# A change to a kernel

A Trainium2 kernel in Tile. Each change is traced through the code before it is run; then its result is given, and at the end why.

## The inputs

From the reference program:

~~~python
D_MODEL = 2048
BATCH = 1
SEQ = 256
DEPTH = 2
N_MIXERS = 2
HEAD_DIM = 128
ROPE_THETA = 10000.0
NORM_EPS = 1e-6
D_FF = 4 * D_MODEL
Q_BLOCK = 128
NEG = -1e30
BIG = 1e30
NSA_HEADS = D_MODEL // HEAD_DIM
NSA_KV_HEADS = 4
NSA_GROUP = NSA_HEADS // NSA_KV_HEADS
CMP_BLOCK = 32
CMP_STRIDE = 16
CMP_HIDDEN = 2 * HEAD_DIM
SLC_BLOCK = 64
SLC_TOPN = 16
SLC_QCHUNK = 64
WIN = 512
NSA_IN = NSA_HEADS * HEAD_DIM + 6 * NSA_KV_HEADS * HEAD_DIM + 3 * NSA_HEADS
DIFF_HEADS = D_MODEL // (2 * HEAD_DIM)
DIFF_IN = 3 * DIFF_HEADS * 2 * HEAD_DIM
kernel_name = "hybrid_nsa_diffattn_sqrelu_adaln"
_drawn_inputs = setup_inputs
def setup_inputs(seed: int = 0) -> dict:
    key = jax.random.key(seed)
    ks = jax.random.split(key, 24)
    f32 = jnp.float32
    D, L = D_MODEL, DEPTH
    n_nsa = (DEPTH + 1) // 2
    n_diff = DEPTH // 2
    def nrm(k, shape, s):
        return jax.random.normal(k, shape, f32) * s
    x = nrm(ks[0], (BATCH, SEQ, D), 1.0)
    c = nrm(ks[1], (BATCH, D), 1.0)
    positions = (jax.random.randint(ks[2], (BATCH, 1), 0, 1024, dtype=jnp.int32)
                 + jnp.arange(SEQ, dtype=jnp.int32)[None, :])
    return {
        "x": x,
        "c": c,
        "positions": positions,
        "ada_w": nrm(ks[3], (L, D, 6 * D), 0.5 * D ** -0.5),
        "ada_b": nrm(ks[4], (L, 6 * D), 0.01),
        "attn_norm_g": 1.0 + nrm(ks[5], (L, D), 0.02),
        "mlp_norm_g": 1.0 + nrm(ks[6], (L, D), 0.02),
        "mlp_w1": nrm(ks[7], (L, D, D_FF), D ** -0.5),
        "mlp_w2": nrm(ks[8], (L, D_FF, D), D_FF ** -0.5),
        "nsa_w_in": nrm(ks[9], (n_nsa, D, NSA_IN), D ** -0.5),
        "nsa_w_out": nrm(ks[10], (n_nsa, NSA_HEADS * HEAD_DIM, D), (NSA_HEADS * HEAD_DIM) ** -0.5),
        "nsa_q_norm": 1.0 + nrm(ks[11], (n_nsa, HEAD_DIM), 0.02),
        "nsa_k_norm": 1.0 + nrm(ks[12], (n_nsa, 3, HEAD_DIM), 0.02),
        "nsa_cmp_pos": nrm(ks[13], (n_nsa, 2, CMP_BLOCK, HEAD_DIM), 0.1),
        "nsa_cmp_w1": nrm(ks[14], (n_nsa, 2, CMP_BLOCK, HEAD_DIM, CMP_HIDDEN), (CMP_BLOCK * HEAD_DIM) ** -0.5),
        "nsa_cmp_w2": nrm(ks[15], (n_nsa, 2, CMP_HIDDEN, HEAD_DIM), CMP_HIDDEN ** -0.5),
        "diff_w_in": nrm(ks[16], (n_diff, D, DIFF_IN), D ** -0.5),
        "diff_w_out": nrm(ks[17], (n_diff, DIFF_HEADS * 2 * HEAD_DIM, D), (DIFF_HEADS * 2 * HEAD_DIM) ** -0.5),
        "diff_q_norm": 1.0 + nrm(ks[18], (n_diff, HEAD_DIM), 0.02),
        "diff_k_norm": 1.0 + nrm(ks[19], (n_diff, HEAD_DIM), 0.02),
        "diff_lambda": nrm(ks[20], (n_diff, 4, HEAD_DIM), 0.1),
        "diff_sub_norm": 1.0 + nrm(ks[21], (n_diff, 2 * HEAD_DIM), 0.02),
    }
def setup_inputs(seed=0):
    import zlib
    import numpy as np
    out = dict(_drawn_inputs(seed))
    spreads = {}
    factors = {'attn_norm_g': 8.0,
     'mlp_norm_g': 4.423,
     'nsa_q_norm': 8.0,
     'nsa_k_norm': 8.0,
     'nsa_cmp_pos': 6.113,
     'diff_q_norm': 8.0,
     'diff_k_norm': 8.0,
     'diff_sub_norm': 8.0}
    for name, (base, spread) in spreads.items():
        noise = np.random.default_rng([zlib.crc32(name.encode()), seed]).standard_normal(out[name].shape)
        drawn = base * np.exp(spread * noise) if base else spread * noise
        out[name] = __import__('jax').numpy.asarray(drawn.astype(out[name].dtype))
    for name, factor in factors.items():
        out[name] = (out[name] * factor).astype(out[name].dtype)
    return out
~~~

## The kernel

This version passes the check below.

~~~python
import math
from contextlib import ExitStack
import numpy as np
import concourse.bacc as bacc
import concourse.bass as bass
import concourse.tile as tile
from concourse import mybir
from concourse.bass_utils import run_bass_kernel_spmd
F32 = mybir.dt.float32
F32R = mybir.dt.float32r
BF16 = mybir.dt.bfloat16
I32 = mybir.dt.int32
AF = mybir.ActivationFunctionType
ALU = mybir.AluOpType
PSUM = bass.MemoryType.PSUM
P = 128
T = 256
TT = T // P
D = 2048
KT = D // P
DFF = 8192
DEPTH = 2
TW = T + 2
HP_OFF = 0
ZR = 1
ZE = 5
TOFF = 100
TOFF2 = 0
TOFF3 = 0
AOFF = 150
PMA = ((0, 1), (0, 2), (1, 1))
RA, RB, RC = 1.1, 1.0, 1.6
DR = 1.0
MR0 = 0.4
MR1 = 0.3
CR = (0, 0, 1, 1, 1)
PS_MM, PS_SD, PS_SC = 4, 1, 3
NEARLY = 2
PEK = [k for k in range(16) if k % 8 not in (2, 5, 7)]
ACT_SET = "natural_log_exp_and_others"
DH = 128
HALF = DH // 2
EPS = 1e-6
THETA = 10000.0
NEG = -1e30
HEADS = 16
GROUPS = 4
CMP_BLOCK = 32
CMP_STRIDE = 16
NCMP = (T - CMP_BLOCK) // CMP_STRIDE + 1
LAM_INIT = 0.8 - 0.6 * math.exp(-0.3 * 1)
GATE_PAD = 128
WS_COLS = 3 * 512 + GATE_PAD
NVEC = 6 * KT
SM_C = 0
SM_B = SM_C + KT
SM_AG = SM_B + DEPTH * NVEC
SM_MG = SM_AG + DEPTH * KT
SM_POS = SM_MG + DEPTH * KT
SM_SUB = SM_POS + 2 * CMP_BLOCK
SM_N = SM_SUB + 2
ROW_Q, ROW_KC, ROW_KS, ROW_KW, ROW_DQ, ROW_DK, ROW_LAM = 0, 1, 2, 3, 4, 5, 6
CO_ID, CO_INV, CO_RM, CO_M0 = 0, 128, 192, 193
CO_N = CO_M0 + 288
def build(nc, a):
    with tile.TileContext(nc) as tc, ExitStack() as ctx:
        emit(ctx, tc, nc, a)
def emit(ctx, tc, nc, a):
    pool = lambda name, **kw: ctx.enter_context(tc.tile_pool(name=name, **kw))
    cst = pool("cst", bufs=1)
    xp = pool("xp", bufs=1)
    actp = pool("actp", bufs=8)
    rawp = pool("rawp", bufs=5)
    adap = pool("adap", bufs=3)
    whp = pool("whp", bufs=3)
    wlp = pool("wlp", bufs=3)
    kvp = pool("kvp", bufs=1)
    sm = pool("sm", bufs=2)
    wkp = pool("wkp", bufs=1)
    mmp = pool("mmp", bufs=PS_MM, space=PSUM)
    sdp = pool("sdp", bufs=PS_SD, space=PSUM)
    scp = pool("scp", bufs=PS_SC, space=PSUM) if PS_SC else sdp
    V, S, G, TE = nc.vector, nc.scalar, nc.gpsimd, nc.tensor
    def act(out, in_, func=AF.Copy, **kw):
        return S.activation(out=out, in_=in_, func=func, **kw)
    def tt(out, in0, in1, op):
        V.tensor_tensor(out=out, in0=in0, in1=in1, op=op)
    def stt(out, in0, scalar, in1, op0, op1, **kw):
        V.scalar_tensor_tensor(out, in0, scalar, in1, op0=op0, op1=op1, **kw)
    def ts(out, in0, s1, s2, op0, op1=None):
        if op1 is None:
            V.tensor_scalar(out, in0, s1, None, op0=op0)
        else:
            V.tensor_scalar(out, in0, s1, s2, op0=op0, op1=op1)
    def sd(name):
        return sdp.tile([P, 512], F32, tag="sd", name=name)
    def sc(name):
        return scp.tile([P, 512], F32, tag="sc" if PS_SC else "sd", name=name)
    smallT = cst.tile([P, SM_N], F32, name="smallT")
    nc.sync.dma_start(smallT, a["smallT"])
    co = cst.tile([P, CO_M0], F32, name="co")
    nc.sync.dma_start(co, a["consts"][:, :CO_M0])
    posi = cst.tile([P, 3], I32, name="posi")
    xT = xp.tile([P, KT, T], F32, name="xT")
    for q in range(4):
        nc.sync.dma_start(xT[:, q * 4:(q + 1) * 4, :], a["xT"][:, q * 4:(q + 1) * 4, :])
    ident = co[:, CO_ID:CO_ID + P]
    ones = cst.tile([P, P], F32, name="ones")
    V.memset(ones, 1.0)
    nhalf = cst.tile([P, 8], F32, name="nhalf")
    V.memset(nhalf, -0.5)
    rowmask = co[:16, CO_RM:CO_RM + 1]
    S.preload_act_table_set(ACT_SET)
    cbc = cst.tile([P, D], F32, name="cbc")
    cs = cst.tile([P, KT], F32, name="cs")
    cT = smallT[:, SM_C:SM_C + KT]
    act(cs, cT, AF.Exp, scale=-1.0)
    ts(cs, cs, 1.0, None, ALU.add)
    V.reciprocal(cs, cs)
    tt(cs, cs, cT, ALU.mult)
    for q in range(4):
        ps = sc("cps")
        dg = wkp.tile([P, 4, P], F32, tag="PT", name="dg", bufs=2)
        tt(dg, ident.unsqueeze(1).to_broadcast([P, 4, P]),
           cs[:, q * 4:q * 4 + 4].unsqueeze(2).to_broadcast([P, 4, P]), ALU.mult)
        TE.matmul(ps, ones, dg.rearrange("p a b -> p (a b)"), start=True, stop=True)
        act(cbc[:, q * 512:(q + 1) * 512], ps)
    adaacc = {}
    mod = cst.tile([P, DEPTH, 6, KT], F32, name="mod")
    bT = smallT[:, SM_B:SM_B + DEPTH * NVEC].rearrange("p (l v) -> p l v", l=DEPTH)
    last_load = [None]
    def acc_tile(l, vec):
        if (l, vec) not in adaacc:
            adaacc[l, vec] = sm.tile([P, KT, 2], F32, tag="adaacc", name="adaacc", bufs=3)
        return adaacc[l, vec]
    def ada_tile(l, vec, kt):
        e = vec * KT + kt
        for j in range(2):
            r = adap.tile([P, 1024], F32, tag="ada", name="adaraw")
            if last_load[0] is not None:
                with tc.issue_after(last_load[0]):
                    nc.sync.dma_start(r, a["adaT"][l, e, j])
            else:
                nc.sync.dma_start(r, a["adaT"][l, e, j])
            acc = acc_tile(l, vec)[:, kt, j:j + 1]
            with tc.high_priority(offset=-AOFF if (l, vec) > (0, 1) else 0):
                stt(r, r, 1.0, cbc[:, j * 1024:(j + 1) * 1024], ALU.mult, ALU.mult, accum_out=acc)
    def ada_pe(kt):
        ps = sc("adps")
        r = actp.tile([P, KT, P], F32, tag="act", name="adapw")
        nc.sync.dma_start(r, a["adaP"][PEK.index(kt)])
        for k in range(KT):
            TE.matmul(ps[:, :P], r[:, k, :], cs[:, k:k + 1].to_broadcast([P, P]),
                      start=(k == 0), stop=(k == KT - 1))
        ts(mod[:, 0, 0, kt:kt + 1], ps[:, 0:1], bT[:, 0, kt:kt + 1], None, ALU.add)
    def ada_one(l, vec, kt):
        e = vec * KT + kt
        ac = acc_tile(l, vec)
        stt(mod[:, l, vec, kt:kt + 1], ac[:, kt, 0:1], bT[:, l, e:e + 1], ac[:, kt, 1:2], ALU.add, ALU.add)
    def ada_vec(l, vec):
        e = vec * KT
        m = mod[:, l, vec, :]
        tt(m, acc_tile(l, vec)[:, :, 0], acc_tile(l, vec)[:, :, 1], ALU.add)
        tt(m, m, bT[:, l, e:e + KT], ALU.add)
    ada_q = []
    for l in range(DEPTH):
        for vec in range(6):
            if (l, vec) in ((0, 0), (0, 1)):
                continue
            for kt in range(KT):
                ada_q.append((l, vec, kt))
    ada_pos = [0]
    ada_credit = [0.0]
    def ada_step(rate):
        ada_credit[0] += rate
        while ada_credit[0] >= 1.0 - 1e-9 and ada_pos[0] < len(ada_q):
            l, vec, kt = ada_q[ada_pos[0]]
            ada_tile(l, vec, kt)
            ada_pos[0] += 1
            ada_credit[0] -= 1.0
            if kt == KT - 1:
                ada_vec(l, vec)
    def ada_until(l, vec):
        while ada_pos[0] < len(ada_q) and ada_q[ada_pos[0]][:2] <= (l, vec):
            ada_credit[0] = 0.0
            ada_step(1.0)
    def split(raw, n=1024):
        with tc.high_priority(offset=HP_OFF):
            return split_(raw, n)
    def split_(raw, n=1024):
        H = whp.tile([P, 1024], F32R, tag="wh", name="wH")
        L = wlp.tile([P, 1024], F32R, tag="wl", name="wL")
        act(H[:, :n], raw[:, :n])
        tt(L[:, :n], raw[:, :n], H[:, :n].bitcast(F32), ALU.subtract)
        return H, L
    def load(src, n=1024):
        raw = rawp.tile([P, 1024], F32, tag="raw", name="raw")
        with tc.high_priority(offset=HP_OFF):
            last_load[0] = nc.sync.dma_start(raw[:, :n], src).ins
        return raw
    def act_tile(name):
        return actp.tile([P, 2, 4, TW], F32R, tag="act", name=name)
    def xs_mm(ps, tiles, kt, t, H, L, off, n, first, last):
        at = tiles[kt // 4]
        xh = at[:, 0, kt % 4, t * P:(t + 1) * P]
        xl = at[:, 1, kt % 4, t * P:(t + 1) * P]
        TE.matmul(ps, xh, H[:, off:off + n], start=first, stop=False)
        TE.matmul(ps, xh, L[:, off:off + n], start=False, stop=False)
        TE.matmul(ps, xl, H[:, off:off + n], start=False, stop=last)
    def ws_mm(ps, tiles, kt, H, L, off, first, last, w=T):
        at = tiles[kt // 4]
        xh = at[:, 0, kt % 4, :w]
        xl = at[:, 1, kt % 4, :w]
        TE.matmul(ps, H[:, off:off + P], xh, start=first, stop=False)
        TE.matmul(ps, H[:, off:off + P], xl, start=False, stop=False)
        TE.matmul(ps, L[:, off:off + P], xh, start=False, stop=last)
    def mm_tile(name):
        return mmp.tile([P, 512], F32, tag="mm", name=name)
    def xs_group(name, srcs, tiles, rate, extra=None):
        ps = [mm_tile(f"{name}{t}") for t in range(TT)]
        for u in range(4):
            for hf in range(2):
                H, L = split(load(srcs(u)[hf]))
                for j in range(2):
                    kt = u * 4 + hf * 2 + j
                    for t in range(TT):
                        xs_mm(ps[t], tiles, kt, t, H, L, j * 512, 512, kt == 0, kt == KT - 1)
            ada_step(rate)
            if extra is not None:
                extra(u)
        return ps
    def ws_part(ps, srcs, tiles, rate, us):
        for u in us:
            for hf in range(2):
                H, L = split(load(srcs(u)[hf]))
                for j in range(2):
                    kt = u * 4 + hf * 2 + j
                    for n in range(4):
                        ws_mm(ps[n // 2][:, (n % 2) * T:(n % 2 + 1) * T], tiles, kt, H, L,
                              j * 512 + n * P, kt == 0 and n % 2 == 0, kt == KT - 1 and n % 2 == 1)
            ada_step(rate)
    def ws_group(name, srcs, tiles, rate):
        ps = [mm_tile(f"{name}{t}") for t in range(2)]
        ws_part(ps, srcs, tiles, rate, range(4))
        return ps
    def rstd_of(ps, t):
        v, r = t[:, 1, :], t[:, 2, :]
        ts(v, ps[:, :T], 1.0 / D, EPS, ALU.mult, ALU.add)
        y = sm.tile([P, T], F32, tag="nsq", name="ny", bufs=4)
        act(y, v, AF.Ln)
        act(y, y, AF.Exp, scale=-0.5)
        u = sm.tile([P, T], F32, tag="nsq", name="nu", bufs=4)
        stt(u, y, -0.5, v, ALU.mult, ALU.mult)
        tt(u, u, y, ALU.mult)
        stt(r, u, 1.5, y, ALU.add, ALU.mult)
        return r
    class Stats:
        def __init__(self):
            self.t = None
            self.tail = []
        def add(self, kt):
            if self.t is None:
                self.t = wkp.tile([P, 3, T], F32, tag="PT", name="nst", bufs=2)
                act(self.t[:, 0, :], xT[:, kt, :], AF.Square)
                return
            sq = sm.tile([P, T], F32, tag="nsq", name="nsq", bufs=4)
            act(sq, xT[:, kt, :], AF.Square)
            if kt < KT - 3:
                tt(self.t[:, 0, :], self.t[:, 0, :], sq, ALU.add)
            else:
                self.tail.append(sq)
        def rstd(self):
            ps = sd("nps")
            for i, m in enumerate([self.t[:, 0, :]] + self.tail):
                TE.matmul(ps[:, :T], ones, m, start=(i == 0), stop=(i == len(self.tail)))
            return rstd_of(ps, self.t)
    def modulate(tiles, kt, rstd, A, sh):
        t = sm.tile([P, T], F32, tag="nsq", name="nt", bufs=4)
        stt(t, xT[:, kt, :], A, rstd, ALU.mult, ALU.mult)
        H = tiles[kt // 4][:, 0, kt % 4, :T]
        act(H, t, AF.Identity, bias=sh)
        stt(tiles[kt // 4][:, 1, kt % 4, :T], t, sh, H.bitcast(F32), ALU.add, ALU.subtract)
    Amod = cst.tile([P, DEPTH, 2, KT], F32, name="Amod")
    ag = smallT[:, SM_AG:SM_AG + DEPTH * KT].rearrange("p (l k) -> p l k", l=DEPTH)
    mg = smallT[:, SM_MG:SM_MG + DEPTH * KT].rearrange("p (l k) -> p l k", l=DEPTH)
    def make_A(l, which):
        stt(Amod[:, l, which, :], mod[:, l, 1 if which == 0 else 4, :], 1.0,
            (ag if which == 0 else mg)[:, l, :], ALU.add, ALU.mult)
    nps = sd("nps0")
    for kt in range(KT):
        sq = sm.tile([P, T], F32, tag="nsq", name="nsq0", bufs=4)
        act(sq, xT[:, kt, :], AF.Square)
        TE.matmul(nps[:, :T], ones, sq, start=(kt == 0), stop=(kt == KT - 1))
    rstd = rstd_of(nps, wkp.tile([P, 3, T], F32, tag="PT", name="nst0", bufs=2))
    inv = co[:, CO_INV:CO_INV + HALF]
    trc = cst.tile([P, 3, HALF], F32, name="trc")
    trs = cst.tile([P, 3, 2, HALF], F32, name="trs")
    def trig():
        tb = wkp.tile([P, 4, 3, HALF], F32, tag="PT", name="trb", bufs=2)
        pf = tb[:, 3, 0, 0:3]
        V.tensor_copy(pf, posi)
        ang = tb[:, 0]
        for i in range(3):
            ts(ang[:, i, :], inv, pf[:, i:i + 1], None, ALU.mult)
        magic = 1.5 * 2.0 ** 23
        kf = tb[:, 1]
        ts(kf, ang, 1.0 / (2 * math.pi), magic, ALU.mult, ALU.add)
        ts(kf, kf, magic, None, ALU.subtract)
        kh = tb[:, 2]
        ts(kh, kf, 2.0 ** -11, magic, ALU.mult, ALU.add)
        ts(kh, kh, magic, 2.0 ** 11, ALU.subtract, ALU.mult)
        tt(kf, kf, kh, ALU.subtract)
        p1 = 6.28125
        p2 = float(np.float32(round((2 * math.pi - p1) * 2 ** 22) / 2 ** 22))
        p3 = float(np.float32(2 * math.pi - p1 - p2))
        for p in (p1, p2, p3):
            stt(ang, kh, -p, ang, ALU.mult, ALU.add)
            stt(ang, kf, -p, ang, ALU.mult, ALU.add)
        pi = 3.1415925
        ts(ang, ang, pi, -pi, ALU.min, ALU.max)
        act(trs[:, :, 1, :], ang, AF.Sin)
        ts(trs[:, :, 0, :], trs[:, :, 1, :], -1.0, None, ALU.mult)
        stt(ang, ang, -1.0, ang, ALU.mult, ALU.max)
        ts(ang, ang, -1.0, math.pi / 2, ALU.mult, ALU.add)
        last = act(trc, ang, AF.Sin)
        with tc.issue_after(last.ins):
            S.preload_act_table_set(ACT_SET)
    def rope_table(row, lo, n, name):
        rb = sm.tile([P, 2, HALF], F32, tag="rb", name="rb", bufs=1)
        nc.scalar.dma_start(rb.rearrange("p a b -> p (a b)"),
                            a["rows"][:, row * DH:(row + 1) * DH].to_broadcast([P, DH]))
        tab = cst.tile([P, 2, 2, 2, HALF], F32, tag="tab", name=name, bufs=2)
        c, s = tab[:, 0, 0:n], tab[:, 1, 0:n]
        tt(c, trc[:, lo:lo + n].unsqueeze(2).to_broadcast([P, n, 2, HALF]),
           rb.unsqueeze(1).to_broadcast([P, n, 2, HALF]), ALU.mult)
        for hh in range(2):
            tt(s[:, :, hh, :], trs[:, lo:lo + n, hh, :],
               rb[:, 1 - hh, :].unsqueeze(1).to_broadcast([P, n, HALF]), ALU.mult)
        return (tab[:, 0].rearrange("p t h e -> p t (h e)"), tab[:, 1])
    def sumsq(src, n, name):
        ss = sm.tile([P, 4], F32, tag="ss", name=name, bufs=4)
        for h in range(n):
            jk = sm.tile([P, DH], F32, tag="jk", name="jk", bufs=1)
            act(jk[:src.shape[0], :], src[:, h, :], AF.Square, accum_out=ss[:src.shape[0], h:h + 1])
        return ss
    def rope(dst, src, tab, t, n, np_=P):
        C, Sn = tab
        t2 = sm.tile([P, 4, DH], F32, tag="t2", name="t2", bufs=1)
        tt(dst, src, C[:np_, t].unsqueeze(1).to_broadcast([np_, n, DH]), ALU.mult)
        for hh in range(2):
            tt(t2[:np_, :n, hh * HALF:(hh + 1) * HALF], src[:, :, (1 - hh) * HALF:(2 - hh) * HALF],
               Sn[:np_, t, hh].unsqueeze(1).to_broadcast([np_, n, HALF]), ALU.mult)
        tt(dst, dst, t2[:np_, :n], ALU.add)
    def k_norm_rope(src, tab, t, n, np_=P):
        ss = sumsq(src, n, "kss")
        r = sm.tile([P, 4], F32, tag="ss", name="krs", bufs=4)
        ts(r[:np_, :n], ss[:np_, :n], 1.0 / DH, EPS, ALU.mult, ALU.add)
        G.tensor_tensor(out=r[:np_, :n], in0=r[:np_, :n], in1=nhalf[:np_, :n], op=ALU.pow)
        kn = sm.tile([P, 4, DH], F32, tag="qr", name="kn")
        for h in range(n):
            act(kn[:np_, h, :], src[:, h, :], AF.Copy, scale=r[:np_, h:h + 1])
        kr = sm.tile([P, 4, DH], F32, tag="qr", name="kr")
        rope(kr[:np_, :n], kn[:np_, :n], tab, t, n, np_)
        return kr
    def q_norm_rope(src, tab, t):
        ss = sumsq(src, 4, "qss")
        qs = sm.tile([P, 2, 4], F32, tag="qs", name="qs", bufs=4)
        ts(qs[:, 0], ss, EPS * DH, None, ALU.add)
        G.tensor_tensor(out=qs[:, 0], in0=qs[:, 0], in1=nhalf[:, :4], op=ALU.pow)
        ts(qs[:, 1], qs[:, 0], -1.0, None, ALU.mult)
        qr = sm.tile([P, 4, DH], F32, tag="qr", name="qr")
        rope(qr, src, tab, t, 4)
        return qr, qs
    def transpose4(src):
        ps = sd("tps")
        with tc.high_priority(offset=-TOFF):
            for h in range(4):
                TE.transpose(ps[:, h * P:(h + 1) * P], src[:, h, :], ident)
        return ps.rearrange("p (h t) -> p h t", h=4)
    class Turn:
        def __init__(self, l, which):
            self.l, self.which, self.st = l, which, Stats()
            self.z = [act_tile(f"z_{l}_{which}_{i}") for i in range(4)]
        def ready(self):
            l, w = self.l, self.which
            ada_until(l, 4 if w else 1)
            make_A(l, w)
            sh = mod[:, l, 3 if w else 0, :]
            for i in range(4):
                b = sh[:, i * 4:i * 4 + 4].unsqueeze(2).to_broadcast([P, 4, 2])
                act(self.z[i][:, 0, :, T:TW], b)
                tt(self.z[i][:, 1, :, T:TW], b, self.z[i][:, 0, :, T:TW].bitcast(F32), ALU.subtract)
        def scale(self, kt):
            A = Amod[:, self.l, self.which, kt:kt + 1]
            H = self.z[kt // 4][:, 0, kt % 4, :T]
            act(H, xT[:, kt, :], AF.Copy, scale=A)
            stt(self.z[kt // 4][:, 1, kt % 4, :T], xT[:, kt, :], A, H.bitcast(F32), ALU.mult, ALU.subtract)
        def pair(self, names, srcs, evac):
            l, w = self.l, self.which
            hh = None
            done = 0
            for g in range(2):
                if g == 0:
                    ps = [sc(f"{names[g]}{n}") for n in range(3)] + [mm_tile(f"{names[g]}3")]
                    pa = ps
                else:
                    ps = [mm_tile(f"{names[g]}{n}") for n in range(3)] + [sd(f"{names[g]}3")]
                for u in range(4):
                    for hf in range(2):
                        H, L = split(load(srcs[g](u)[hf]))
                        for j in range(2):
                            kt = u * 4 + hf * 2 + j
                            for n in range(4):
                                ws_mm(ps[n][:, :TW], self.z, kt, H, L, j * 512 + n * P,
                                      kt == 0, kt == KT - 1, TW)
                    p = g * 4 + u
                    if p == ZR:
                        self.r = self.st.rstd()
                        hh = [act_tile(f"hn_{l}_{w}_{i}") for i in range(4)]
                    if p >= ZR:
                        upto = -(-KT * (p - ZR + 1) // (8 - ZR))
                        for kt in range(done, upto):
                            modulate(hh, kt, self.r, Amod[:, l, w, kt:kt + 1],
                                     mod[:, l, 3 if w else 0, kt:kt + 1])
                        done = upto
                    if p == ZE:
                        evac(0, pa)
            evac(1, ps)
            return hh
    def residual(tn, ps, nb, l, vec, stats):
        for n in range(4):
            kt = nb * 4 + n
            stt(xT[:, kt, :], ps[n // 2][:, (n % 2) * T:(n % 2 + 1) * T], mod[:, l, vec, kt:kt + 1],
                xT[:, kt, :], ALU.mult, ALU.add)
            if stats:
                if nb == 3:
                    tn.scale(kt)
                tn.st.add(kt)
        if stats and nb == 2:
            tn.ready()
            for kt in range(12):
                tn.scale(kt)
    def w_out_phase(name, src, tiles, l, rate):
        tn = Turn(l, 1)
        early = [[mm_tile(f"{name}{nb}_{t}") for t in range(2)] for nb in range(NEARLY)]
        for nb in range(NEARLY):
            ws_part(early[nb], lambda u: src[nb, u], tiles, rate, range(3))
        ada_until(l, 2)
        for nb in range(4):
            if nb < NEARLY:
                ps = early[nb]
                ws_part(ps, lambda u: src[nb, u], tiles, rate, range(3, 4))
            else:
                ps = ws_group(f"{name}{nb}_", lambda u: src[nb, u], tiles, rate)
            residual(tn, ps, nb, l, 2, True)
        return tn
    def hidden(dst, b, rl):
        sq = sm.tile([P, 512], F32, tag="pp", name="sq", bufs=4)
        act(sq, rl, AF.Square)
        H = dst[:, 0, b * 2:b * 2 + 2, :T]
        act(H, sq.rearrange("p (a t) -> p a t", a=2))
        tt(dst[:, 1, b * 2:b * 2 + 2, :T], sq.rearrange("p (a t) -> p a t", a=2), H.bitcast(F32), ALU.subtract)
    def z_evac(tn, ps, n, out, func):
        y = sm.tile([P, T], F32, tag="nsq", name="zy", bufs=4)
        tt(y, ps[n][:, :T], tn.r, ALU.mult)
        b = sm.tile([P, 1], F32, tag="zb", name="zb", bufs=4)
        act(b, ps[n][:, T:T + 1])
        act(out, y, func, bias=b)
    def mlp(l, tn, rates, final):
        for c in range(4):
            hid = [None] * 4 if c == 0 else [act_tile(f"hd_{l}_{c}_{i}") for i in range(4)]
            for nb in range(4):
                if c == 0 and nb < 2:
                    if nb == 1:
                        continue
                    def evac(g, zs):
                        hid[g] = act_tile(f"hd_{l}_0_{g}")
                        for b in range(2):
                            rl = sm.tile([P, 512], F32, tag="qr", name="rl")
                            for n in range(2):
                                z_evac(tn, zs, b * 2 + n, rl[:, n * T:(n + 1) * T], AF.Relu)
                            hidden(hid[g], b, rl)
                    h2 = tn.pair([f"m1_{l}_z{g}_" for g in range(2)],
                                 [lambda u, g=g: a["w1"][l, g, u] for g in range(2)], evac)
                    hid[2:] = [act_tile(f"hd_{l}_0_{g}") for g in range(2, 4)]
                    continue
                ps = ws_group(f"m1_{l}_{c}_{nb}_", lambda u: a["w1"][l, c * 4 + nb, u], h2, rates[1][nb] if c == 0 else rates[0])
                for b in range(2):
                    rl = sm.tile([P, 512], F32, tag="qr", name="rl")
                    act(rl, ps[b], AF.Relu)
                    hidden(hid[nb], b, rl)
            last = c == 3 and not final
            if last:
                tn = Turn(l + 1, 0)
            for nb in range(4):
                ps = ws_group(f"m2_{l}_{c}_{nb}_", lambda u: a["w2"][l, c, nb, u], hid, rates[1][4] if c == 0 and nb == 0 else rates[0])
                if c == 0 and nb == 0:
                    ada_until(l, 5)
                residual(tn, ps, nb, l, 5, last)
                if c == 3 and final:
                    nc.scalar.dma_start(a["out"][:, nb * 4:(nb + 1) * 4, :], xT[:, nb * 4:(nb + 1) * 4, :])
        return tn
    maskb = cst.tile([P, 288], BF16, name="maskb")
    identb = cst.tile([P, P], BF16, name="identb")
    mask0 = maskb[:, 0:272]
    maskA = maskb[:, 272:288]
    causal = maskb[:, 0:P]
    h = [act_tile(f"h_{i}") for i in range(4)]
    kT = kvp.tile([P, GROUPS, 528], F32, tag="kT", name="kT")
    Vt = kvp.tile([P, TT, 2, 512], F32, tag="Vt", name="Vt")
    vcmp = cst.tile([P, GROUPS, DH], F32, name="vcmp")
    V.memset(vcmp, 0.0)
    gate = cst.tile([P, TT, 48], F32, name="gate")
    ps_c = [[mm_tile(f"psc{i}{b}") for b in range(2)] for i in range(2)]
    ps_v = [sc(f"psv{t}") for t in range(TT)]
    ps_g = sd("psg")
    for kt in range(KT):
        ada_tile(0, 1, kt)
        if kt in PEK:
            ada_pe(kt)
        else:
            ada_tile(0, 0, kt)
            ada_one(0, 0, kt)
        ada_one(0, 1, kt)
        stt(Amod[:, 0, 0, kt:kt + 1], mod[:, 0, 1, kt:kt + 1], 1.0, ag[:, 0, kt:kt + 1], ALU.add, ALU.mult)
        H, L = split(load(a["ws"][kt, :, :1024]))
        H2, L2 = split(load(a["ws"][kt, :, 1024:], WS_COLS - 1024), WS_COLS - 1024)
        modulate(h, kt, rstd, Amod[:, 0, 0, kt:kt + 1], mod[:, 0, 0, kt:kt + 1])
        f, la = kt == 0, kt == KT - 1
        for i in range(2):
            for n in range(4):
                ws_mm(ps_c[i][n // 2][:, (n % 2) * T:(n % 2 + 1) * T], h, kt, H, L, i * 512 + n * P, f and n % 2 == 0,
                      la and n % 2 == 1)
        for t in range(TT):
            xs_mm(ps_v[t], h, kt, t, H2, L2, 0, 512, f, la)
        ws_mm(ps_g[:, :T], h, kt, H2, L2, 512, f, la)
    kcT = [actp.tile([P, GROUPS, 272], F32, tag="act", name=f"kcT{i}") for i in range(2)]
    for i in range(2):
        V.memset(kcT[i][:, :, 256:272], 0.0)
        for b in range(2):
            act(kcT[i][:, b * 2:b * 2 + 2, 0:T], ps_c[i][b].rearrange("p (g t) -> p g t", g=2))
    for t in range(TT):
        act(Vt[:, t, 0, :], ps_v[t])
    gT = wkp.tile([P, T], F32, tag="PcT", name="gT", bufs=1)
    act(gT[:48, :], ps_g[:48, :T])
    for t in range(TT):
        ps = sd("gps")
        TE.transpose(ps[:, :48], gT[:48, t * P:(t + 1) * P], ident[:48, :48])
        act(gate[:, t, :], ps[:, :48], AF.Exp, scale=-1.0)
    ts(gate, gate, 1.0, None, ALU.add)
    V.reciprocal(gate, gate)
    nc.sync.dma_start(posi, a["posT"])
    trig()
    mk = wkp.tile([P, 288], F32, tag="qT", name="mk", bufs=1)
    nc.sync.dma_start(mk, a["consts"][:, CO_M0:CO_N])
    V.tensor_copy(maskb, mk)
    V.tensor_copy(identb, ident)
    tab_c = rope_table(ROW_KC, 2, 1, "tab_c")
    posE = smallT[:, SM_POS:SM_POS + 2 * CMP_BLOCK]
    w2c = wkp.tile([P, 2, 2, DH], F32, tag="qT", name="w2c", bufs=1)
    nc.scalar.dma_start(w2c, a["cw2"])
    def cmp_start(i):
        return sd("hidps")
    def cmp_part(i, hp, lu):
        kv = kcT[i].rearrange("p g (n l) -> p l g n", l=CMP_STRIDE)
        raws = [load(a["cw1"][i, lu, :, q * 1024:(q + 1) * 1024]) for q in range(2)]
        bl = actp.tile([P, 8, 4, 16], F32, tag="act", name="bl")
        l0 = lu * 8
        n0 = l0 // CMP_STRIDE
        tt(bl, kv[:, l0 % CMP_STRIDE:l0 % CMP_STRIDE + 8, :, n0:n0 + 16],
           posE[:, i * CMP_BLOCK + l0:i * CMP_BLOCK + l0 + 8].unsqueeze(2).unsqueeze(3)
           .to_broadcast([P, 8, 4, 16]), ALU.add)
        for j in range(8):
            TE.matmul(hp[:64, :256], bl[:, j].rearrange("p g n -> p (g n)"),
                      raws[j // 4][:, j % 4 * 256:(j % 4 + 1) * 256], start=(l0 + j == 0), stop=(l0 + j == 31))
    def cmp_end(i, hp):
        e = wkp.tile([64, 256], F32, tag="PcT", name="he", bufs=1)
        act(e, hp[:64, :256], AF.Exp, scale=-1.0)
        ts(e, e, 1.0, None, ALU.add)
        V.reciprocal(e, e)
        tt(e, hp[:64, :256], e, ALU.mult)
        tp = sd("htp")
        for f in range(2):
            TE.transpose(tp[:, f * 64:(f + 1) * 64], e[:, f * P:(f + 1) * P], ident[:64, :64])
        if i == 0:
            hT = wkp.tile([P, 2, 64], F32, tag="PcT", name="hT", bufs=1)
            V.tensor_copy(hT, tp[:, :128].rearrange("p (f n) -> p f n", f=2))
            kp = sd("kcp")
            for f in range(2):
                TE.matmul(kp[:64, :DH], hT[:, f, :], w2c[:, 0, f, :], start=(f == 0), stop=(f == 1))
            kr = k_norm_rope(kp[:64, :DH].unsqueeze(1), tab_c, 0, 1, 64)
            kq = sd("kcq")
            TE.transpose(kq[:, :64], kr[:64, 0, :], ident[:64, :64])
            V.tensor_copy(kT[:, :, 256:272], kq[:, :64].rearrange("p (g n) -> p g n", g=4))
        else:
            hT = wkp.tile([P, 2, 64], F32, tag="PcT", name="hTv", bufs=1)
            V.tensor_copy(hT, tp[:, :128].rearrange("p (f n) -> p f n", f=2))
            vp = sd("vcp")
            for g in range(4):
                for f in range(2):
                    TE.matmul(vp[:16, g * DH:(g + 1) * DH], hT[:, f, g * 16:(g + 1) * 16], w2c[:, 1, f, :],
                              start=(f == 0), stop=(f == 1))
            ts(vcmp[:16].rearrange("p g d -> p (g d)"), vp[:16, :], rowmask, None, ALU.mult)
    tab_ks = rope_table(ROW_KS, 0, 2, "tab_ks")
    tab_kw = rope_table(ROW_KW, 0, 2, "tab_kw")
    blocks = a["wi"]
    def k_block(bi, tab, offs, ps):
        for t in range(TT):
            kr = k_norm_rope(ps[t].rearrange("p (g d) -> p g d", g=4), tab, t, 4)
            tp = transpose4(kr)
            act(kT[:, :, offs[t]:offs[t] + P], tp)
    hidk = cmp_start(0)
    ps = xs_group("k0_", lambda u: blocks[0, u], h, RA, lambda u: cmp_part(0, hidk, u))
    k_block(0, tab_ks, (128, 0), ps)
    cmp_end(0, hidk)
    hidv = cmp_start(1)
    ps = xs_group("k1_", lambda u: blocks[1, u], h, RA, lambda u: cmp_part(1, hidv, u))
    k_block(1, tab_kw, (272, 400), ps)
    cmp_end(1, hidv)
    ps = xs_group("vw_", lambda u: blocks[2, u], h, RA)
    for t in range(TT):
        act(Vt[:, t, 1, :], ps[t])
    tab_q = rope_table(ROW_Q, 0, 2, "tab_q")
    o = []
    for g in range(GROUPS):
        ps = xs_group(f"q{g}_", lambda u: blocks[3 + g, u], h, RB)
        qT = wkp.tile([P, 4, TT, P], F32, tag="qT", name="qT", bufs=1)
        qss = []
        for t in range(TT):
            qr, qs = q_norm_rope(ps[t].rearrange("p (g d) -> p g d", g=4), tab_q, t)
            qss.append(qs)
            tp = transpose4(qr)
            act(qT[:, :, t, :], tp)
        og = act_tile(f"o_{g}")
        o.append(og)
        for r in range(4):
            hd = g * 4 + r
            kg = kT[:, g]
            Pt = []
            for t in range(TT):
                s1 = sc("sc1")
                Pm = sm.tile([P, 528], F32, tag="pp", name="Pm", bufs=4)
                mx = sm.tile([P, 3], F32, tag="mx", name="mx", bufs=4)
                su = sm.tile([P, 3], F32, tag="mx", name="su", bufs=4)
                if t == 0:
                    TE.matmul(s1[:, :272], qT[:, r, t, :], kg[:, 128:400], start=True, stop=False)
                    TE.matmul(s1[:, :272], identb, mask0, start=False, stop=True)
                    segs = ((2, s1[:, 144:272], Pm[:, 144:272]), (1, s1[:, 0:128], Pm[:, 16:144]),
                            (0, s1[:, 128:144], Pm[:, 0:16]))
                else:
                    s2 = sc("sc2")
                    TE.matmul(s1[:, :272], qT[:, r, t, :], kg[:, 0:272], start=True, stop=False)
                    TE.matmul(s1[:, 0:128], identb, causal, start=False, stop=False)
                    TE.matmul(s1[:, 256:272], identb, maskA, start=False, stop=True)
                    TE.matmul(s2[:, :256], qT[:, r, t, :], kg[:, 272:528], start=True, stop=False)
                    TE.matmul(s2[:, 128:256], identb, causal, start=False, stop=True)
                    segs = ((2, s2[:, 0:256], Pm[:, 272:528]), (1, s1[:, 0:256], Pm[:, 16:272]),
                            (0, s1[:, 256:272], Pm[:, 0:16]))
                for b, src, _ in segs:
                    V.tensor_reduce(out=mx[:, b:b + 1], in_=src, axis=mybir.AxisListType.X, op=ALU.max)
                ts(mx, mx, qss[t][:, 1, r:r + 1], None, ALU.mult)
                for b, src, dst in segs:
                    act(dst, src, AF.Exp, scale=qss[t][:, 0, r:r + 1], bias=mx[:, b:b + 1],
                        accum_out=su[:, b:b + 1])
                V.reciprocal(su, su)
                tt(su, su, gate[:, t, hd:hd + 33:16], ALU.mult)
                for b, _, dst in segs:
                    if (t, b) in PMA:
                        act(dst, dst, AF.Copy, scale=su[:, b:b + 1])
                    else:
                        ts(dst, dst, su[:, b:b + 1], None, ALU.mult)
                Pt.append(Pm)
            PT = wkp.tile([P, 2, 512], F32, tag="PT", name="PT", bufs=2)
            for br in range(2):
                pp = sd("ptps")
                o0, o1 = 16 + br * P, 16 + br * T
                k0, k1 = o1 + (1 - br) * P, o1 + br * P
                srcs = (Pt[0][:, o0:o0 + P], Pt[1][:, k0:k0 + P], Pt[1][:, k1:k1 + P], Pt[br][:, 0:P])
                for j, s_ in enumerate(srcs):
                    TE.transpose(pp[:, j * P:(j + 1) * P], s_, ident)
                act(PT[:, br, :], pp)
            ops = sd("ops")
            for br in range(2):
                TE.matmul(ops[:, 0:T], Vt[:, 0, br, g * DH:(g + 1) * DH], PT[:, br, 0:T],
                          start=(br == 0), stop=False)
                TE.matmul(ops[:, P:T], Vt[:, 1, br, g * DH:(g + 1) * DH], PT[:, br, T:384],
                          start=False, stop=False)
            TE.matmul(ops[:, 0:T], vcmp[:, g, :], PT[:, :, 384:512], start=False, stop=True)
            act(og[:, 0, r, :T], ops[:, 0:T])
            tt(og[:, 1, r, :T], ops[:, 0:T], og[:, 0, r, :T].bitcast(F32), ALU.subtract)
    stn = w_out_phase("nwo", a["nwo"], o, 0, RC)
    tn = mlp(0, stn, (MR0, CR), False)
    tab_dq = rope_table(ROW_DQ, 0, 2, "tab_dq")
    tab_dk = rope_table(ROW_DK, 0, 2, "tab_dk")
    lamb = sm.tile([P, 4, DH], F32, tag="t2", name="lamb", bufs=1)
    nc.scalar.dma_start(lamb.rearrange("p a b -> p (a b)"),
                        a["rows"][:, ROW_LAM * DH:(ROW_LAM + 4) * DH].to_broadcast([P, 4 * DH]))
    lamt = cst.tile([P, 4], F32, name="lamt")
    lj = sm.tile([P, DH], F32, tag="jk", name="lj", bufs=1)
    for i in range(2):
        stt(lj, lamb[:, 2 * i, :], 1.0, lamb[:, 2 * i + 1, :], ALU.mult, ALU.mult,
            accum_out=lamt[:, i:i + 1])
    act(lamt[:, 0:2], lamt[:, 0:2], AF.Exp)
    tt(lamt[:, 2:3], lamt[:, 0:1], lamt[:, 1:2], ALU.subtract)
    ts(lamt[:, 3:4], lamt[:, 2:3], LAM_INIT, -1.0, ALU.add, ALU.mult)
    nlam = lamt[:, 3:4]
    subg = cst.tile([P, 2], F32, name="subg")
    ts(subg, smallT[:, SM_SUB:SM_SUB + 2], 1.0 - LAM_INIT, None, ALU.mult)
    od = []
    for g in range(4):
        vd = kvp.tile([P, TT, 512], F32, tag="Vt", name="vd", bufs=1)
        kd = kvp.tile([P, 4, TT, P], F32, tag="kT", name="kd", bufs=1)
        def k_evac(t, src):
            kr = k_norm_rope(src.rearrange("p (g d) -> p g d", g=4), tab_dk, t, 4)
            act(kd[:, :, t, :], transpose4(kr))
        if g == 0:
            def evac(which, zs):
                vz = wkp.tile([P, 4, T], F32, tag="qT", name="vz", bufs=1)
                for n in range(4):
                    z_evac(tn, zs, n, vz[:, n, :], AF.Identity)
                for t in range(TT):
                    ps = sd("vzt") if which == 0 else sc("vzt")
                    for n in range(4):
                        TE.transpose(ps[:, n * P:(n + 1) * P], vz[:, n, t * P:(t + 1) * P], ident)
                    if which == 0:
                        act(vd[:, t, :], ps)
                    else:
                        k_evac(t, ps)
            h1 = tn.pair(["dvz_", "dkz_"], [lambda u: a["di"][0, u], lambda u: a["di"][1, u]], evac)
        else:
            ps = xs_group(f"dv{g}_", lambda u: a["di"][g * 3, u], h1, DR)
            for t in range(TT):
                act(vd[:, t, :], ps[t])
            ps = xs_group(f"dk{g}_", lambda u: a["di"][g * 3 + 1, u], h1, DR)
            for t in range(TT):
                k_evac(t, ps[t])
        ps = xs_group(f"dq{g}_", lambda u: a["di"][g * 3 + 2, u], h1, DR)
        qT = wkp.tile([P, 4, TT, P], F32, tag="qT", name="dqT", bufs=1)
        qss = []
        for t in range(TT):
            qr, qs = q_norm_rope(ps[t].rearrange("p (g d) -> p g d", g=4), tab_dq, t)
            qss.append(qs)
            act(qT[:, :, t, :], transpose4(qr))
        og = act_tile(f"od_{g}")
        od.append(og)
        for hh in range(2):
            aT = wkp.tile([P, 2, 512], F32, tag="PT", name="aT", bufs=2)
            aps = sd("aps")
            for t in range(TT):
                n = (t + 1) * P
                s = sc("dsc").rearrange("p (c k) -> p c k", c=2)
                for c in range(2):
                    TE.matmul(s[:, c, :n], qT[:, hh * 2 + c, t, :],
                              kd[:, hh * 2 + c].rearrange("p t k -> p (t k)")[:, :n],
                              start=True, stop=False)
                    TE.matmul(s[:, c, t * P:n], identb, causal, start=False, stop=True)
                mx = sm.tile([P, 3], F32, tag="mx", name="dmx", bufs=4)
                su = sm.tile([P, 3], F32, tag="mx", name="dsu", bufs=4)
                V.tensor_reduce(out=mx[:, 0:2], in_=s[:, :, :n], axis=mybir.AxisListType.X, op=ALU.max)
                tt(mx[:, 0:2], mx[:, 0:2], qss[t][:, 1, hh * 2:hh * 2 + 2], ALU.mult)
                Pm = sm.tile([P, 2, T], F32, tag="pp", name="dPm", bufs=4)
                for c in range(2):
                    act(Pm[:, c, :n], s[:, c, :n], AF.Exp, scale=qss[t][:, 0, hh * 2 + c:hh * 2 + c + 1],
                        bias=mx[:, c:c + 1], accum_out=su[:, c:c + 1])
                V.reciprocal(su[:, 0:2], su[:, 0:2])
                tt(su[:, 1:2], su[:, 1:2], nlam, ALU.mult)
                ts(Pm[:, 1, :n], Pm[:, 1, :n], su[:, 1:2], None, ALU.mult)
                stt(Pm[:, 0, :n], Pm[:, 0, :n], su[:, 0:1], Pm[:, 1, :n], ALU.mult, ALU.add)
                for j in range(t + 1):
                  with tc.high_priority(offset=-TOFF2):
                    TE.transpose(aps[:, (t + j) * P:(t + j + 1) * P], Pm[:, 0, j * P:(j + 1) * P], ident)
            V.tensor_copy(aT[:, 0, :384], aps[:, :384])
            ops = sd("dops").rearrange("p (t e) -> p t e", t=2)
            TE.matmul(ops[:, 0, :], aT[:, 0, 0:P], vd[:, 0, hh * T:(hh + 1) * T], start=True, stop=True)
            for j in range(2):
                TE.matmul(ops[:, 1, :], aT[:, 0, (1 + j) * P:(2 + j) * P], vd[:, j, hh * T:(hh + 1) * T],
                          start=(j == 0), stop=(j == 1))
            ss = sm.tile([P, 4], F32, tag="ss", name="dss", bufs=4)
            on = sm.tile([P, TT, T], F32, tag="pp", name="on", bufs=4)
            for t in range(TT):
                act(on[:, t, :], ops[:, t, :], AF.Square, accum_out=ss[:, t:t + 1])
            ts(ss[:, 0:2], ss[:, 0:2], 1.0 / T, EPS, ALU.mult, ALU.add)
            G.tensor_tensor(out=ss[:, 2:4], in0=ss[:, 0:2], in1=nhalf[:, 0:2], op=ALU.pow)
            for t in range(TT):
                act(on[:, t, :], ops[:, t, :], AF.Copy, scale=ss[:, 2 + t:3 + t])
            tp = sd("otp").rearrange("p (e t) -> p e t", e=2)
            for e in range(2):
                for t in range(TT):
                  with tc.high_priority(offset=-TOFF3):
                    TE.transpose(tp[:, e, t * P:(t + 1) * P], on[:, t, e * P:(e + 1) * P], ident)
            for e in range(2):
                Hd = og[:, 0, hh * 2 + e, :T]
                act(Hd, tp[:, e, :], AF.Copy, scale=subg[:, e:e + 1])
                stt(og[:, 1, hh * 2 + e, :T], tp[:, e, :], subg[:, e:e + 1], Hd.bitcast(F32),
                    ALU.mult, ALU.subtract)
    stn = w_out_phase("dwo", a["dwo"], od, 1, DR)
    mlp(1, stn, (MR1, CR), True)
    ada_until(DEPTH - 1, 5)
def c_(v):
    return np.ascontiguousarray(v)
def kernel(x, c, positions, ada_w, ada_b, attn_norm_g, mlp_norm_g, mlp_w1, mlp_w2,
           nsa_w_in, nsa_w_out, nsa_q_norm, nsa_k_norm, nsa_cmp_pos, nsa_cmp_w1, nsa_cmp_w2,
           diff_w_in, diff_w_out, diff_q_norm, diff_k_norm, diff_lambda, diff_sub_norm):
    f = lambda v: np.asarray(v)
    (x, c, positions, ada_w, ada_b, attn_norm_g, mlp_norm_g, mlp_w1, mlp_w2, nsa_w_in, nsa_w_out,
     nsa_q_norm, nsa_k_norm, nsa_cmp_pos, nsa_cmp_w1, nsa_cmp_w2, diff_w_in, diff_w_out, diff_q_norm,
     diff_k_norm, diff_lambda, diff_sub_norm) = [f(v) for v in (
         x, c, positions, ada_w, ada_b, attn_norm_g, mlp_norm_g, mlp_w1, mlp_w2, nsa_w_in, nsa_w_out,
         nsa_q_norm, nsa_k_norm, nsa_cmp_pos, nsa_cmp_w1, nsa_cmp_w2, diff_w_in, diff_w_out, diff_q_norm,
         diff_k_norm, diff_lambda, diff_sub_norm)]
    def fm(v):
        return v.reshape(-1, P).T
    def units(w):
        k, n = w.shape
        return c_(w.reshape(k // 512, 2, 2, P, n // 512, 512).transpose(4, 0, 1, 3, 2, 5).reshape(
            n // 512, k // 512, 2, P, 1024))
    ins = {}
    ins["xT"] = c_(x[0].T.reshape(KT, P, T).transpose(1, 0, 2))
    ins["smallT"] = c_(np.concatenate(
        [fm(c[0]), fm(ada_b.reshape(-1)), fm(attn_norm_g.reshape(-1)), fm(mlp_norm_g.reshape(-1)),
         nsa_cmp_pos[0].reshape(2 * CMP_BLOCK, DH).T, fm(diff_sub_norm[0])], axis=1))
    ins["rows"] = c_(np.concatenate(
        [nsa_q_norm[0], nsa_k_norm[0].reshape(-1), diff_q_norm[0], diff_k_norm[0],
         diff_lambda[0].reshape(-1)])[None, :])
    cpos = positions[0][np.minimum(CMP_STRIDE * (np.arange(P) % 16) + CMP_BLOCK - 1, T - 1)]
    ins["posT"] = c_(np.stack([positions[0, :P], positions[0, P:], cpos], axis=1))
    ins["adaT"] = c_(ada_w.transpose(0, 2, 1).reshape(DEPTH, NVEC, P, 2, D // 2).transpose(0, 1, 3, 2, 4))
    ins["adaP"] = c_(ada_w[0][:, :D].reshape(KT, P, KT, P).transpose(2, 1, 0, 3)[PEK])
    wi = nsa_w_in[0]
    q_, kc, vc, ks, vs, kw, vw, ga = np.split(wi, [2048, 2560, 3072, 3584, 4096, 4608, 5120], axis=1)
    ins["ws"] = c_(np.concatenate(
        [kc, vc, vs, ga, np.zeros((D, GATE_PAD - 48), np.float32)], axis=1).reshape(KT, P, WS_COLS))
    ins["wi"] = units(np.concatenate([ks, kw, vw, q_], axis=1))
    ins["nwo"] = units(nsa_w_out[0])
    dq, dk, dv = np.split(diff_w_in[0], 3, axis=1)
    ins["di"] = units(np.concatenate(
        [m[:, i * 512:(i + 1) * 512] for i in range(4) for m in (dv, dk, dq)], axis=1))
    ins["dwo"] = units(diff_w_out[0])
    ins["w1"] = c_(np.stack([units(mlp_w1[l]) for l in range(DEPTH)]))
    ins["w2"] = c_(np.stack([np.stack([units(mlp_w2[l, i * 2048:(i + 1) * 2048]) for i in range(4)])
                             for l in range(DEPTH)]))
    ins["cw1"] = c_(nsa_cmp_w1[0].reshape(2, 4, 8, DH, 256).transpose(0, 1, 3, 2, 4).reshape(2, 4, DH, 2048))
    ins["cw2"] = c_(nsa_cmp_w2[0].reshape(2, 2, P, DH).transpose(2, 0, 1, 3))
    qi = np.arange(P)
    caus = np.where(qi[None, :] <= qi[:, None], 0.0, NEG)
    def cmask(t):
        n = np.arange(16)
        tok = qi[:, None] + t * P
        m = np.where((CMP_STRIDE * n + CMP_BLOCK - 1)[None, :] <= tok, 0.0, NEG)
        m[:, NCMP] = np.where(tok[:, 0] < CMP_BLOCK - 1, 0.0, NEG)
        return m
    inv = (THETA ** (-np.arange(HALF) / HALF)).astype(np.float32)
    ins["consts"] = c_(np.concatenate(
        [np.eye(P), np.broadcast_to(inv, (P, HALF)), (np.arange(P) < NCMP)[:, None],
         caus, cmask(0), caus, cmask(1)], axis=1).astype(np.float32))
    nc = bacc.Bacc("TRN2", target_bir_lowering=False, num_devices=1)
    a = {n: nc.dram_tensor(n, list(v.shape), mybir.dt.from_np(v.dtype), kind="ExternalInput").ap()
         for n, v in ins.items()}
    a["out"] = nc.dram_tensor("out_xT", [P, KT, T], F32, kind="ExternalOutput").ap()
    build(nc, a)
    nc.finalize() if not nc.is_finalized() else None
    res = run_bass_kernel_spmd(nc, [ins], core_ids=[0])
    o = res.results[0]["out_xT"]
    return c_(np.asarray(o).transpose(1, 0, 2).reshape(D, T).T)[None]
~~~

## The check

Each version is built for the chip and then run in the instruction-level simulator with its race detector on. The run must end, and the outputs must be finite and agree with the reference within bounds. A version can fail by a data race, a semaphore race, a deadlock, NaN or inf, wrong values, a read of memory that it has not written, or a refusal by the build. The simulator fills memory that was never written with NaN and refuses most reads of bytes that still belong to an earlier tile. Tile gives a tile its slot at its first write; tiles of one tag take their slots in the order in which the code first writes them, while other ready work may be reordered; a deadlock over slots is found when the kernel is built.

## Change 1, to the kernel above

~~~diff
--- before.py
+++ after.py
@@ -748,7 +748,7 @@
             aps = sd("aps")
             for t in range(TT):
                 n = (t + 1) * P
-                s = sc("dsc").rearrange("p (c k) -> p c k", c=2)
+                s = sd("dsc").rearrange("p (c k) -> p c k", c=2)
                 for c in range(2):
                     TE.matmul(s[:, c, :n], qT[:, hh * 2 + c, t, :],
                               kd[:, hh * 2 + c].rearrange("p t k -> p (t k)")[:, :n],
~~~

### Trace

1. The single hunk, in the differential-attention head loop: the score tile `s` ("dsc") moves from `sc(...)` to `sd(...)`. It leaves pool `scp` (tag "sc", `PS_SC` = 3 slots) for pool `sdp` (tag "sd", `PS_SD` = 1 slot). The shape stays `[P, 512]` F32, viewed as `[P, 2, 256]`. Indices, engines and flags are unchanged.

2. Space and legality. `sd` returns `sdp.tile([P, 512], F32, tag="sd")`: 512 × 4 = 2048 bytes a partition, one bank, the same size as an "sc" tile. The pools still hold 4 + 1 + 3 = 8 banks, because "sc" keeps other users ("cps", "sc1", "psv", the `pair` tiles). `s` stays in PSUM, written by TensorE and read by VectorE and ScalarE, all legal there. No refusal on space or operands arises.

3. Who writes `s` before its reads? For each `c`, `TE.matmul(s[:, c, :n], ..., start=True, stop=False)` writes all `n` columns, and the mask matmul adds onto `s[:, c, t * P:n]`. The `start=True` of c = 1 clears the bank's bits only after both matmuls of c = 0. The Trainium skill, "PSUM — Partial Sum Buffer", states that such a matmul clears bits and leaves data, and that matmuls complete in program order. The reads `s[:, :, :n]` and `s[:, c, :n]` cover written columns only. The values would be the same in either pool.

4. The question is now the one slot of tag "sd". Its tiles in one `hh` trip, in the order of their tile() calls: `aps`, `s` (t = 0), `s` (t = 1), `ops` ("dops"), `tp` ("otp"). `aps = sd("aps")` is called before the `t` loop, but a tile takes its slot at its first write, so the call alone holds nothing. The order of first writes decides.

5. First trip, g = 0, hh = 0, t = 0, n = 128. The previous "sd" tile is the `transpose4(qr)` result for t = 1, released after `act(qT[:, :, t, :], ...)`. `s` (t = 0) is first written by the c = 0 matmul and takes the slot. It is read by `V.tensor_reduce` and the two `Exp` activations into `Pm`, then released. Next `TE.transpose(aps[:, (t + j) * P:(t + j + 1) * P], Pm[:, 0, j * P:(j + 1) * P], ident)` with j = 0 writes `aps[:, 0:128]`. This is the first write of `aps`, and the slot is free by then, since `Pm` depends on the last reads of `s`. A deadlock at t = 0 is therefore excluded.

6. Same trip, t = 1, n = 256. `s = sd("dsc")` is a new tile and its first matmul needs the slot. `aps` holds it. `aps` is released only after all its accessors:
 - the transposes j = 0, 1 of t = 1 into `aps[:, 128:256]` and `aps[:, 256:384]`;
 - `V.tensor_copy(aT[:, 0, :384], aps[:, :384])`, which stands after the `t` loop.

7. What do those accessors wait on? The two transposes read `Pm[:, 0, 0:128]` and `Pm[:, 0, 128:256]` of t = 1. That `Pm` is written by `act(Pm[:, c, :n], s[:, c, :n], AF.Exp, ...)`, which reads `s` of t = 1. The chain closes on itself: the write of `s` (t = 1) waits for the release of `aps`; the release waits for the copy and the t = 1 transposes; these wait for `Pm` (t = 1); `Pm` waits for `s` (t = 1).

8. Can reordering escape it? An escape needs `s` (t = 1) to be written and consumed before the first write of `aps`: its inputs `qT` and `kd` are ready early, `Pm` has 4 slots of tag "pp", and the `aps` transposes could all come later. Tiles of one tag, however, are first written in the order the code writes them: `s` (t = 0), `aps`, `s` (t = 1). `aps` gets the slot before the second `s`. `tc.high_priority(offset=-TOFF2)` has `TOFF2 = 0` and does not alter that order. With one slot and two tiles that must be live together, the cycle holds on every schedule.

9. Remaining places. `ops` is first written after the copy out of `aps`, and no accessor of `ops` depends on `tp`, so each gets the slot in turn. A middle trip (g = 1, hh = 1) and the last (g = 3, hh = 1) repeat the sequence of steps 5 to 7. In the earlier version `s` rotated through the three "sc" banks while `aps` held "sd", which kept the two apart.

10. Weighing. No fault of space, operand or value was found. The slot cycle between `aps` and the second `s` is certain, appears in the first head pair of layer 1, and a deadlock over slots is found at build time, before any simulation. The forecast is a deadlock reported by the build.

Verdict before the run: it deadlocks (chance of passing: 3 in 100).

### Result

The version deadlocked.

~~~text
DeadlockException: Deadlock detected!
Tile dsc_14871 (needed by I-14872, InstMatmult from kernel.py::753) is waiting for a slot of tag 'sd' of pool 'sdp' (bufs=1); all of that tag's slots are held by aps_14853.
Tile vd_14970 (needed by I-15142, InstActivation from kernel.py::85) is waiting for a slot of tag 'Vt' of pool 'kvp' (bufs=1); all of that tag's slots are held by vd_13934.
Tile dq1_0_15372 (needed by I-15380, InstMatmult from kernel.py::207) is waiting for a slot of tag 'mm' of pool 'mmp' (bufs=4); all of that tag's slots are held by dk1_0_15144, dk1_1_15145, dv1_0_14972, dv1_1_14973.
Tile wH_15436 (needed by I-15438, InstActivation from kernel.py::85) is waiting for a slot of tag 'wh' of pool 'whp' (bufs=3); all of that tag's slots are held by wH_15376, wH_15394, wH_15418.
Tile raw_15716 (needed by I-15717, InstDMACopy from kernel.py::199) is waiting for a slot of tag 'raw' (without tag= or offset=, a tile's tag is its name) of pool 'rawp' (bufs=5); all of that tag's slots are held by raw_15434, raw_15458, raw_15476, raw_15500, raw_15518.
If the tiles on a line above must be live at the same time, raise bufs= for their tag or give some of them another tag.
  line 860, in kernel: build(nc, a)
  line 66, in build: with tile.TileContext(nc) as tc, ExitStack() as ctx:
~~~

## Trying a fix

Steps 6 to 8 found this cycle: `dsc_14871`, needed by the matmul at line 753, is the second score tile, and `aps_14853` holds the only slot of tag 'sd'. The repair must give `aps` another tag; "sc" keeps the changed line.

~~~diff
--- before.py
+++ after.py
@@ -746,5 +746,5 @@
         for hh in range(2):
             aT = wkp.tile([P, 2, 512], F32, tag="PT", name="aT", bufs=2)
-            aps = sd("aps")
+            aps = sc("aps")
             for t in range(TT):
                 n = (t + 1) * P
~~~

With `aps` in "sc", the "sd" tiles of a trip are both scores, `ops` and `tp`. Each is consumed without needing a later "sd" tile, so the slot passes on. `aps` takes one of three "sc" slots and is released by the copy into `aT`; the only other "sc" tiles nearby are those of `pair`, which are also released in order. Pools stay at eight banks and values are unchanged. The small risk left is a fault in a new schedule. Chance of passing: 95 in 100.

The patched version passed the check.

The run confirms that moving `aps` to tag "sc" removes the cycle while both scores stay on "sd"; it does not show the version on a chip, where the patched version was not run. The patch cures the fault for the check and gives up one "sc" slot while `aps` is live. The forecast's "the only other "sc" tiles nearby are those of `pair`" is false: `sc("vzt")` in `evac` is another. The try's "must give `aps` another tag" is too strong: with `s` back on "sc" the kernel before change 1 passed, and the message also names raising `bufs=`, which here would need a bank from another pool, since the pools already hold all eight.

## Why change 1 failed

The rule is Tile's slot rule, given with the check: a tile takes its slot at its first write, and tiles of one tag are first written in code order. Before the change `aps` spanned the `t` loop too; what protected it was that `s` lived on tag "sc" with 3 slots, so no other "sd" tile was first written while `aps` was live.

On a chip. The build stops while the instructions are being ordered, so no program exists and nothing reaches a chip.

The trace in hindsight. The forecast of a deadlock was right. Steps 6, 7 and 8 decided it and hold, and the message's first line bears them out. The message does not print the trip, so g = 0, hh = 0 rests on the code; the names of g = 1 on the later lines fit it: dq1_0 waits for an 'mm' slot, and the dk1 and dv1 tiles hold all four. The value argument of step 3 was not run for the failing version; the patched version, with `s` still on "sd", passed with values within bounds.

To carry over. When a tile moves to a tag with `bufs=1`, list that tag's tiles in order of first write and check whether one still has accessors pending, such as a tile filled across loop trips, when the next is first written. If those accessors depend on the next tile, the build deadlocks.
